# A change to a kernel

A Trainium2 kernel in Tile for eight cores. Each change is traced through the code before it is run; then its result is given, and at the end why.

## The inputs

From the reference program:

~~~python
D_MODEL = 1024
BATCH = 1
SEQ = 256
DEPTH = 1
DEC_BATCH = 1
DEC_SEQ = 512
PAST_LEN = 128
HEAD_DIM = 64
N_Q_HEADS = 8
N_KV_HEADS = 2
GQA_GROUP = N_Q_HEADS // N_KV_HEADS
ATTN_WIDTH = N_Q_HEADS * HEAD_DIM
KV_WIDTH = N_KV_HEADS * HEAD_DIM
WINDOW = 128
BLOCK = 128
ROPE_DIM = HEAD_DIM // 4
ROPE_THETA = 500000.0
HYENA_WIDTH = D_MODEL // 2
HYENA_ORDER = 2
SHORT_CONV = 3
FILTER_EMB = 33
FILTER_HIDDEN = 64
N_DIRS = 2
FILTER_OUT = N_DIRS * HYENA_ORDER * HYENA_WIDTH
DECAY_PCT_SHORT = 0.3
DECAY_PCT_LONG = 1.5
DECAY_TARGET = 1e-2
DECAY_SHIFT = 0.05
D_FF = 4 * D_MODEL
NORM_EPS = 1e-6
Q_END = ATTN_WIDTH
K_END = Q_END + KV_WIDTH
V_END = K_END + KV_WIDTH
HY_END = V_END + (HYENA_ORDER + 1) * HYENA_WIDTH
IN_PROJ_WIDTH = HY_END + 2 * D_MODEL
NEG_INF = -1e30
kernel_name = 'hybrid_swa_hyena_adaln_encoder'
~~~

The reference program's inputs, by name, type and shape, before any split over the cores:

~~~text
x_prompt: bfloat16 [1, 256, 1024]
x_sample: bfloat16 [1, 512, 1024]
c_prompt: bfloat16 [1, 1024]
c_sample: bfloat16 [1, 1024]
w_ada: bfloat16 [1, 1024, 6144]
b_ada: bfloat16 [1, 6144]
norm1_g: bfloat16 [1, 1024]
w_in: bfloat16 [1, 1024, 4352]
attn_sink: bfloat16 [1, 8]
conv_w: bfloat16 [1, 3, 1536]
conv_b: bfloat16 [1, 1536]
filt_w1: bfloat16 [1, 33, 64]
filt_b1: bfloat16 [1, 64]
filt_freq1: bfloat16 [1, 64]
filt_w2: bfloat16 [1, 64, 64]
filt_b2: bfloat16 [1, 64]
filt_freq2: bfloat16 [1, 64]
filt_w3: bfloat16 [1, 64, 2048]
hyena_bias: bfloat16 [1, 2, 512]
w_attn_o: bfloat16 [1, 512, 1024]
w_hyena_o: bfloat16 [1, 512, 1024]
w_out: bfloat16 [1, 1024, 1024]
norm2_g: bfloat16 [1, 1024]
w_up: bfloat16 [1, 1024, 4096]
w_down: bfloat16 [1, 4096, 1024]
w_ada_final: bfloat16 [1024, 2048]
b_ada_final: bfloat16 [2048]
final_g: bfloat16 [1024]
~~~

## The kernel

This version passes the check below.

~~~python
import math
from contextlib import ExitStack
import numpy as np
import ml_dtypes
from concourse import mybir, bass
from concourse.libnrt import PhysicalAddress, get_dma_mask_from_physical, logical_to_physical_core_id
FP = mybir.dt.float32
BF = mybir.dt.bfloat16
ACT = mybir.ActivationFunctionType
ALU = mybir.AluOpType
AX = mybir.AxisListType
ALLC = ("core_a", "core_b", "hbm")
G = [list(range(8))]
EPS = 1e-6
def bc(ap, dim, n):
    shp = list(ap.shape)
    shp[dim] = n
    return ap.broadcast_to(shp)
def input_shard_spec():
    return {
        "c_sample": (None, ALLC),
        "c_prompt": (None, ALLC),
        "w_ada": (None, ALLC, None),
        "w_ada_final": (ALLC, None),
        "w_up": (None, None, ALLC),
        "w_down": (None, ALLC, None),
    }
def _tables():
    bf = ml_dtypes.bfloat16
    perm = np.concatenate([np.arange(0, 512, 2), np.arange(1, 512, 2)])
    t = np.arange(512, dtype=np.float64)
    k = np.arange(512, dtype=np.float64) + 0.5
    ang = 2 * np.pi * np.outer(t, k) / 1024.0
    c, s = np.cos(ang), np.sin(ang)
    def part(a):
        return np.ascontiguousarray(a.reshape(4, 128, -1).transpose(1, 0, 2))
    fwd = np.stack([part(c[perm]), part(s[perm])], axis=1)
    inv = np.stack([part(c.T), part(s.T)], axis=1)
    def zfeat(L):
        tt = np.linspace(0.0, 1.0, L, dtype=np.float32)[:, None]
        w = (2.0 * math.pi * np.arange(L, dtype=np.float32)[:, None] / L).astype(np.float32)
        fr = np.linspace(1e-4, 15, 16, dtype=np.float32)[None, :]
        return np.concatenate([tt, np.cos(fr * w), -np.sin(fr * w)], axis=-1), tt
    z5, t5 = zfeat(512)
    z2, t2 = zfeat(256)
    z = np.concatenate([z5[perm], z2], 0).T.astype(np.float32)
    zh = z.astype(bf)
    z = np.concatenate([zh, (z - zh.astype(np.float32)).astype(bf)], 0)
    tt = np.concatenate([t5[perm], t2], 0)
    mx, mn = math.log(1e-2) / 0.3, math.log(1e-2) / 1.5
    deltas = np.abs(np.linspace(mn, mx, 512, dtype=np.float32))
    dec = np.exp(-tt * deltas[None, :]) + 0.05
    dec = dec.reshape(6, 128, 8, 64).transpose(1, 2, 0, 3)
    inv_freq = 500000.0 ** (-np.arange(8, dtype=np.float32) * 2.0 / 16)
    pos = np.concatenate([np.arange(512), np.arange(256)]).astype(np.float32)
    a = inv_freq[:, None] * pos[None, :]
    rope = np.stack([np.concatenate([np.cos(a), np.cos(a)], 0),
                     np.concatenate([-np.sin(a), np.sin(a)], 0)], 1)
    ident = np.eye(128, dtype=np.float32)
    qi = np.arange(128)[:, None]
    kj = np.arange(128)[None, :]
    mprev = np.where(kj >= qi, 0.0, -1e30)
    mnext = np.where(kj <= qi, 0.0, -1e30)
    swap = np.zeros((128, 128), np.float32)
    for b in (0, 64):
        for i in range(16):
            swap[b + (i + 8) % 16, b + i] = 1.0
    misc = np.concatenate([ident, mprev, mnext, swap], 1)
    return dict(fwd=fwd.astype(bf), inv=inv.astype(bf), z=z, dec=np.ascontiguousarray(dec).astype(bf),
                rope=rope.astype(bf), misc=misc.astype(bf))
def kernel(tc, ins, outs):
    nc = tc.nc
    T = _tables()
    d_fwd = nc.inline_tensor(T["fwd"], name="k_fwd")
    d_inv = nc.inline_tensor(T["inv"], name="k_inv")
    d_z = nc.inline_tensor(T["z"], name="k_z")
    d_dec = nc.inline_tensor(T["dec"], name="k_dec")
    d_rope = nc.inline_tensor(T["rope"], name="k_rope")
    d_misc = nc.inline_tensor(T["misc"], name="k_misc")
    V, A, P, PE, S = nc.vector, nc.scalar, nc.gpsimd, nc.tensor, nc.sync
    SEQ = ((0, 0, 512), (1, 512, 256))
    def after(inst, other):
        tc.add_manual_dep(inst.ins, other.ins.name, mybir.DependencyInfo(mybir.DependencyClass.Sync, mybir.DependencyReason.DATA))
    ET = mybir.EngineType
    with ExitStack() as top, ExitStack() as stack:
        top.enter_context(tc.manual_schedule(engines={ET.PE, ET.DVE, ET.Activation, ET.Pool, ET.SP}))
        sb = top.enter_context(tc.sbuf_pool(name="sb", bufs=1))
        wk = top.enter_context(tc.sbuf_pool(name="wk", bufs=2))
        pool1 = stack.enter_context(tc.sbuf_pool(name="ph1", bufs=1))
        px = stack.enter_context(tc.psum_pool(name="px", bufs=3))
        pt = stack.enter_context(tc.psum_pool(name="pt", bufs=2))
        pa_ = stack.enter_context(tc.psum_pool(name="pat", bufs=3))
        def st(shape, dt, name):
            return sb.tile(shape, dt, name=name)
        def s1(shape, dt, name):
            return pool1.tile(shape, dt, name=name)
        cT = st([128, 2], BF, "cT")
        wada = pool1.tile([128, 2048], BF, name="wada", tag="wa")
        xw = pool1.tile([128, 6, 1024], BF, name="xw", tag="xw")
        xin = [xw[:, i] for i in range(6)]
        misc = st([128, 512], BF, "misc")
        ident, mprev, mnext, swap = (misc[:, 128 * i:128 * i + 128] for i in range(4))
        vrow, vrow2 = st([64, 128], BF, "vrow"), st([32, 128], BF, "vrow2")
        zt = s1([66, 768], BF, "zt")
        fw1 = st([66, 64], BF, "fw1")
        fvec = st([64, 4], BF, "fvec")
        fw2 = st([64, 64], BF, "fw2")
        fw3 = st([64, 4, 64], BF, "fw3")
        dec = s1([128, 6, 64], BF, "dec")
        cvr = st([4, 3, 64], BF, "cvr")
        cbr = st([128, 3, 64], BF, "cbr")
        fwdT = s1([128, 2, 4, 512], BF, "fwdT")
        invT = s1([128, 2, 4, 512], BF, "invT")
        hbias = st([128, 2, 64], BF, "hbias")
        wA = s1([128, 8, 128], BF, "wA")
        wB = s1([128, 8, 128], BF, "wB")
        wC = s1([128, 8, 128], BF, "wC")
        wG = s1([128, 8, 256], BF, "wG")
        rope = s1([128, 2, 768], BF, "rope")
        sink = st([128, 1], BF, "sink")
        x96 = st([96, 1024], BF, "x96")
        wo = st([128, 8, 1024], BF, "wo")
        wout = st([128, 8, 1024], BF, "wout")
        def xload(i, E):
            src = ins["x_sample"][0][128 * i:128 * i + 128] if i < 4 else ins["x_prompt"][0][128 * (i - 4):128 * (i - 3)]
            return E.dma_start(out=xin[i], in_=src)
        S.dma_start(out=cT[:, 0:1], in_=ins["c_sample"].rearrange("o p -> p o"))
        xload(0, A)
        S.dma_start(out=cT[:, 1:2], in_=ins["c_prompt"].rearrange("o p -> p o"))
        xload(1, A)
        S.dma_start(out=misc[:], in_=d_misc[:, :])
        for i, nme in enumerate(["filt_b1", "filt_freq1", "filt_b2", "filt_freq2"]):
            P.dma_start(out=fvec[:, i:i + 1], in_=ins[nme].rearrange("o p -> p o"))
        xload(2, S)
        for r in (0, 33):
            P.dma_start(out=fw1[r:r + 33], in_=ins["filt_w1"][0])
        S.dma_start(out=wada[:], in_=ins["w_ada"][0][:, 0:2048])
        xload(3, S)
        S.dma_start(out=zt[:], in_=d_z[:, :])
        P.dma_start(out=vrow[0:48, :], in_=ins["b_ada"].rearrange("o (g p) -> (o g) p", p=128))
        P.dma_start(out=vrow[48:56, :], in_=ins["norm1_g"].rearrange("o (g p) -> (o g) p", p=128))
        pid = S.partition_id()
        kvh = S.snap(pid // 4)
        win = ins["w_in"][0].rearrange("(k p) n -> p k n", p=128)
        HY = 768
        gated = S.dma_start(out=wA[:, :, 0:64], in_=win[:, :, bass.ds(pid * 64 + HY, 64)])
        S.dma_start(out=wA[:, :, 64:128], in_=win[:, :, bass.ds(pid * 64 + HY + 1024, 64)])
        S.dma_start(out=fw2[:], in_=ins["filt_w2"][0])
        S.dma_start(out=wC[:, :, 0:64], in_=win[:, :, bass.ds(kvh * 64 + 640, 64)])
        S.dma_start(out=wC[:, :, 64:128], in_=win[:, :, bass.ds(pid * 64 + HY + 512, 64)])
        xload(4, S)
        xload(5, S)
        cw3 = ins["conv_w"][0].rearrange("t (g c) -> t g c", g=3)
        cb3 = ins["conv_b"].rearrange("o (g c) -> o g c", g=3)
        S.dma_start(out=cvr[0:3], in_=cw3[:, :, bass.ds(pid * 64, 64)])
        S.dma_start(out=cvr[3:4], in_=cb3[:, :, bass.ds(pid * 64, 64)])
        S.dma_start(out=fw3[:], in_=ins["filt_w3"][0].rearrange("h (g c) -> h g c", g=4)[:, :, bass.ds(pid * 64, 64)])
        S.dma_start(out=dec[:], in_=d_dec[:, bass.ds(pid, 1), :, :].rearrange("p o j c -> p (o j) c"))
        S.dma_start(out=wB[:, :, 0:64], in_=win[:, :, bass.ds(pid * 64, 64)])
        S.dma_start(out=wB[:, :, 64:128], in_=win[:, :, bass.ds(kvh * 64 + 512, 64)])
        S.dma_start(out=cbr[:], in_=bc(cb3[:, :, bass.ds(pid * 64, 64)], 0, 128))
        S.dma_start(out=hbias[:], in_=bc(ins["hyena_bias"][:, :, bass.ds(pid * 64, 64)], 0, 128))
        S.dma_start(out=fwdT[:, 1], in_=d_fwd[:, 1])
        S.dma_start(out=fwdT[:, 0], in_=d_fwd[:, 0])
        P.memset(rope[:, 0], 1.0)
        P.memset(rope[:, 1], 0.0)
        S.dma_start(out=rope[0:16], in_=d_rope[:, :, :])
        S.dma_start(out=rope[64:80], in_=d_rope[:, :, :])
        S.dma_start(out=sink[:], in_=bc(ins["attn_sink"][:, bass.ds(pid, 1)], 0, 128))
        S.dma_start(out=invT[:, 0], in_=d_inv[:, 0])
        S.dma_start(out=invT[:, 1], in_=d_inv[:, 1])
        S.dma_start(out=wG[:], in_=win[:, :, bass.ds(pid * 256 + 2304, 256)])
        S.dma_start(out=vrow2[0:8, :], in_=ins["norm2_g"].rearrange("o (g p) -> (o g) p", p=128))
        S.dma_start(out=vrow2[8:16, :], in_=ins["final_g"].rearrange("(g p) -> g p", p=128))
        S.dma_start(out=vrow2[16:32, :], in_=ins["b_ada_final"].rearrange("(g p) -> g p", p=128))
        epst = st([128, 1], FP, "epst")
        V.memset(epst[:], EPS)
        mhalf = st([128, 1], FP, "mhalf")
        V.memset(mhalf[:], -0.5)
        ones = st([128, 128], BF, "ones")
        V.memset(ones[:], 1.0)
        uA = s1([128, 772], BF, "uA")
        uC = s1([128, 772], BF, "uC")
        for u in (uA, uC):
            V.memset(u[:, 0:1], 0.0)
            V.memset(u[:, 513:515], 0.0)
            V.memset(u[:, 771:772], 0.0)
        warm = st([128, 1], FP, "warm")
        A.activation(warm[:], epst[:], ACT.Silu)
        m1a = st([128, 8, 32], FP, "m1a")
        m2a = s1([128, 8, 96], FP, "m2a")
        GT = st([128, 8, 2, 96], BF, "GT")
        AH = st([128, 8, 96], BF, "AH")
        cc = stack.enter_context(tc.collective(replica_groups=G, shared_outs=[m1a[:], m2a[:], GT[:], AH[:]], sems=5))
        sems = list(cc.sems)
        def send(cc, sem, dst, src, **kw):
            inc = cc.remote_dma_broadcast_einops(dst, src, remote_sem=sem, **kw)
            cc.wait_inc(sem, inc, acquire=[dst])
        AG = dict(repeat="R p f -> S p R f")
        A2A = dict(rearrange="R p S c -> S p R c")
        cs = st([128, 2], BF, "cs")
        def mods_send(w, n, al, sem, E):
            ps = pt.tile([128, n, 2], FP, name="mp", tag="t")
            for j in range(n):
                PE.matmul(ps[:, j], w[:, 128 * j:128 * j + 128], cs[:], start=True, stop=True)
            mine = st([128, 2 * n], FP, al.name + "m")
            cp = (V.tensor_copy if E is V else A.copy)(mine[:], ps[:].rearrange("p n c -> p (n c)"))
            send(cc, sem, al[:], mine[:], **AG)
            return cp
        def mods_sum(n, al):
            res = st([128, n, 2], FP, al.name + "s")
            V.tensor_reduce(res[:].rearrange("p n c -> p (n c)"), al[:].rearrange("p r f -> p f r"), AX.X, ALU.add)
            return res
        def bc2(ap):
            return bc(ap.unsqueeze(2), 2, 2)
        ssq = [st([128, 1], FP, f"ssq{i}") for i in range(6)]
        rs1 = [st([128, 1], FP, f"rs1{i}") for i in range(6)]
        xp = {}
        ssqh = st([128, 1], FP, "ssqh")
        def square(i, E, sl=slice(0, 1024), acc=None):
            sqj = wk.tile([128, 1024], BF, name="sqj", tag="sqj", bufs=2)
            acc = ssq[i] if acc is None else acc
            if E is V:
                V.scalar_tensor_tensor(sqj[:, sl], xin[i][:, sl], 1.0, xin[i][:, sl], ALU.mult, ALU.mult, accum_out=acc[:])
            else:
                A.activation(sqj[:, sl], xin[i][:, sl], ACT.Square, accum_out=acc[:])
        def scale_a(i):
            V.tensor_scalar(ssq[i][:], ssq[i][:], 1.0 / 1024, EPS, ALU.mult, ALU.add)
            P.tensor_tensor(rs1[i][:], ssq[i][:], mhalf[:], ALU.pow)
        def scale_b(i):
            V.tensor_scalar(xin[i], xin[i], rs1[i][:], None, ALU.mult)
        def flip(i):
            for k in range(8):
                o = xp[k // 2][:, k % 2, 128 * i:128 * i + 128] if i < 4 else xp[4 + k // 4][:, k % 4, 128 * (i - 4):128 * (i - 3)]
                PE.transpose(o, xin[i][:, 128 * k:128 * k + 128], ident)
        h = s1([128, 8, 768], BF, "h")
        def modulate(sq, k, E):
            t0, n = SEQ[sq][1:]
            src = xp[k // 2][:, k % 2, :] if sq == 0 else xp[4 + k // 4][:, k % 4, :]
            if E is V:
                V.tensor_scalar(h[:, k, t0:t0 + n], src, a1[:, k, sq:sq + 1], m1[:, k, sq:sq + 1], ALU.mult, ALU.add)
            else:
                A.activation(h[:, k, t0:t0 + n], src, ACT.Identity, scale=a1[:, k, sq:sq + 1], bias=m1[:, k, sq:sq + 1])
        MAGIC = 12582912.0
        HV = (slice(0, 384), slice(384, 768))
        fu = s1([64, 768], FP, "fu")
        fr = s1([64, 768], FP, "fr")
        def fpre(pairs):
            res = []
            for sl in HV:
                ps = pa_.tile([64, 384], FP, name="fp", tag="a")
                for i, (lhs, rhs) in enumerate(pairs):
                    PE.matmul(ps[:], lhs, rhs[:, sl], start=(i == 0), stop=(i == len(pairs) - 1))
                res.append(ps)
            return res
        def farg(ps, bi):
            for sl, p in zip(HV, ps):
                A.activation(fu[:, sl], p[:], ACT.Identity, scale=fs[:, bi + 1:bi + 2], bias=fb[:, bi:bi + 1])
        def fred(hv=HV, E=V):
            for sl in hv:
                E.tensor_scalar(fr[:, sl], fu[:, sl], MAGIC, MAGIC, ALU.add, ALU.subtract)
                E.tensor_tensor(fu[:, sl], fu[:, sl], fr[:, sl], ALU.subtract)
        def fsin(o, hv=HV):
            for sl in hv:
                A.activation(o[:, sl], fu[:, sl], ACT.Sin, scale=2 * math.pi * (1 - 2e-7))
        def proj(w, sq, order=range(8), late=False):
            t0, n = SEQ[sq][1:]
            ps = (pa_ if late else pt).tile([128, 512], FP, name="pj", tag="a" if late else "t")
            for i, k in enumerate(order):
                PE.matmul(ps[:, 0:n], w[:, k], h[:, k, t0:t0 + n], start=(i == 0), stop=(i == 7))
            return ps[:, 0:n]
        A.activation(cs[:], cT[:], ACT.Silu)
        square(0, A)
        square(1, V)
        scale_a(0)
        scale_a(1)
        square(2, A)
        hot = pt.tile([128, 512], FP, name="hot", tag="t")
        for b in range(4):
            xp[b] = (px if b < 3 else pa_).tile([128, 2, 512], BF, name="xpa", tag="x" if b < 3 else "a")
        for _ in range(6):
            PE.matmul(hot[:], ident, misc[:], start=True, stop=True)
        scale_b(0)
        scale_a(2)
        scale_b(1)
        cp = mods_send(wada, 16, m1a, sems[0], V)
        after(gated, cp)
        flip(0)
        flip(1)
        fvf = st([64, 4], FP, "fvf")
        V.tensor_copy(fvf[:], fvec[:])
        fs = st([64, 4], FP, "fs")
        V.tensor_scalar(fs[:], fvf[:], 1.0 / (2 * math.pi), None, ALU.mult)
        fb = st([64, 4], FP, "fb")
        V.tensor_tensor(fb[:, 0:3], fvf[:, 0:3], fs[:, 1:4], ALU.mult)
        square(3, A, slice(0, 512))
        square(3, V, slice(512, 1024), ssqh)
        scale_b(2)
        f1 = fpre([(fw1[:], zt)])
        flip(2)
        V.tensor_tensor(ssq[3][:], ssq[3][:], ssqh[:], ALU.add)
        scale_a(3)
        farg(f1, 0)
        vp = pt.tile([128, 56], BF, name="vp", tag="t")
        PE.transpose(vp[:], vrow[0:56, :], ident[0:56, 0:56])
        vec = st([128, 88], FP, "vec")
        m1 = mods_sum(16, m1a)
        scale_b(3)
        V.tensor_copy(vec[:, 0:56], vp[:])
        flip(3)
        h1 = s1([64, 768], FP, "fh1")
        fred(HV[:1], P)
        V.tensor_tensor(m1[:], m1[:], bc2(vec[:, 0:16]), ALU.add)
        a1 = st([128, 8, 2], FP, "a1")
        V.scalar_tensor_tensor(a1[:], m1[:, 8:16], 1.0, bc2(vec[:, 48:56]), ALU.add, ALU.mult)
        h1h = s1([64, 768], BF, "h1h")
        h1l = s1([64, 768], BF, "h1l")
        KO = (2, 0, 3, 1, 4, 5, 6, 7)
        for k in KO:
            modulate(0, k, A if k in (0, 1, 6) else V)
        pA0 = proj(wA, 0, KO)
        cvp = pa_.tile([128, 8], BF, name="cvp", tag="a")
        PE.transpose(cvp[0:64, 0:4], cvr[:, 0, :], ident[0:4, 0:4])
        PE.transpose(cvp[64:128, 0:4], cvr[:, 2, :], ident[0:4, 0:4])
        PE.transpose(cvp[:, 4:8], cvr[:, 0:2, :].rearrange("t g c -> t (g c)"), ident[0:4, 0:4])
        pC0 = proj(wC, 0)
        square(5, A)
        fred(HV[1:], V)
        square(4, V)
        scale_a(4)
        scale_a(5)
        cv = st([128, 8], FP, "cv")
        V.tensor_copy(cv[:], cvp[:])
        w3pm = s1([64, 2, 128], BF, "w3pm")
        f3 = fw3[:].rearrange("h (d o) c -> h d (o c)", d=2)
        V.tensor_tensor(w3pm[:, 0], f3[:, 0], f3[:, 1], ALU.add)
        V.tensor_tensor(w3pm[:, 1], f3[:, 0], f3[:, 1], ALU.subtract)
        for hv in HV:
            fsin(h1, (hv,))
            fsin(h1h, (hv,))
            V.tensor_tensor(h1l[:, hv], h1[:, hv], h1h[:, hv], ALU.subtract)
        A.copy(uA[:, 1:513], pA0)
        scale_b(4)
        scale_b(5)
        f2 = fpre([(fw2[:], h1h), (fw2[:], h1l)])
        A.copy(uC[:, 1:513], pC0)
        farg(f2, 2)
        for b in range(2):
            xp[4 + b] = px.tile([128, 4, 256], BF, name="xpb", tag="x")
        flip(4)
        flip(5)
        dg = s1([128, 3, 128], BF, "dg")
        for i in range(3):
            V.tensor_scalar(dg[:, i], ident, cv[:, i:i + 1], None, ALU.mult)
        fred()
        h2f = s1([64, 768], BF, "fh2")
        KP = (0, 4, 1, 5, 2, 6, 3, 7)
        for k in KP:
            modulate(1, k, V if k > 3 else A)
        fsin(h2f)
        pB0 = proj(wB, 0)
        uB = s1([128, 768], BF, "uB")
        A.copy(uB[:, 0:512], pB0)
        A.activation(warm[0:64], h2f[:, 0:1], ACT.Exp)
        ah = st([128, 8, 96], BF, "ah")
        cC = s1([128, 770], BF, "cC")
        pr = slice(64, 128)
        def conv_c(a, n):
            d = cC[pr, a:a + n]
            A.activation(d, uC[pr, a + 1:a + 1 + n], ACT.Identity, scale=cv[pr, 5:6], bias=cv[pr, 7:8])
            V.scalar_tensor_tensor(d, uC[pr, a:a + n], cv[pr, 4:5], d, ALU.mult, ALU.add)
            V.scalar_tensor_tensor(d, uC[pr, a + 2:a + 2 + n], cv[pr, 6:7], d, ALU.mult, ALU.add)
        taps = pool1.tile([128, 6, 256], BF, name="taps", tag="wa")
        def tap(j2):
            ps = pa_.tile([128, 2, 256], FP, name="tp", tag="a")
            for jj in range(2):
                j = 2 * j2 + jj
                PE.matmul(ps[:, jj], h2f[:, 128 * j:128 * j + 128], w3pm[:].rearrange("h a b -> h (a b)"), start=True, stop=True)
            V.tensor_tensor(taps[:, 2 * j2:2 * j2 + 2].rearrange("p j (g c) -> p j g c", c=64),
                            ps[:].rearrange("p j (g c) -> p j g c", c=64),
                            bc(dec[:, 2 * j2:2 * j2 + 2].unsqueeze(2), 2, 4), ALU.mult)
        xv = s1([128, 6, 128], BF, "xv")
        def conv_mm(js):
            xvp = px.tile([128, 4, 128], FP, name="xvp", tag="x")
            a, b_ = js[0], js[-1] + 1
            for j in js:
                for i in range(3):
                    b = 256 * (j % 2) + j // 2 + i if j < 4 else 514 + 128 * (j - 4) + i
                    src = uA[:, b:b + 256 - j // 2:2] if j < 4 else uA[:, b:b + 128]
                    PE.matmul(xvp[:, j - a], src, dg[:, i], start=(i == 0), stop=(i == 2))
            V.tensor_tensor(xv[:, a:b_].rearrange("p j (g c) -> p j g c", g=2), xvp[:, 0:b_ - a].rearrange("p j (g c) -> p j g c", g=2),
                            bc(cbr[:, 0:3:2, :].unsqueeze(1), 1, b_ - a), ALU.add)
        hb = [wk.tile([128, 128], FP, name="hb", tag="hb") for _ in range(2)]
        for i, N in enumerate((1024, 512)):
            V.tensor_scalar(hb[i][:], hbias[:].rearrange("p o c -> p (o c)"), 2.0 / N, None, ALU.mult)
        for j2 in range(3):
            tap(j2)
        conv_mm(range(4))
        pA1 = proj(wA, 1, KP)
        A.copy(uA[:, 515:771], pA1)
        conv_c(0, 512)
        pC1 = proj(wC, 1)
        A.copy(uC[:, 515:771], pC1)
        pB1 = proj(wB, 1)
        A.copy(uB[:, 512:768], pB1)
        sink_f = st([128, 1], FP, "sinkf")
        nsink = st([128, 1], FP, "nsink")
        V.tensor_copy(sink_f[:], sink[:])
        V.tensor_scalar(nsink[:], sink_f[:], -1.0, None, ALU.mult)
        O = [st([96, 7, 512], BF, f"O{i}") for i in range(2)]
        for o in O:
            P.memset(o[:], 0.0)
        wad2 = pool1.tile([128, 6144], BF, name="wad2", tag="xw")
        S.dma_start(out=wad2[:, 0:2048], in_=ins["w_ada"][0][:, 2048:4096])
        S.dma_start(out=wad2[:, 2048:4096], in_=ins["w_ada"][0][:, 4096:6144])
        S.dma_start(out=wad2[:, 4096:6144], in_=ins["w_ada_final"][:, :])
        S.dma_start(out=wo[0:64], in_=ins["w_attn_o"][0].rearrange("(r p) n -> p r n", p=64))
        S.dma_start(out=wo[64:128], in_=ins["w_hyena_o"][0].rearrange("(r p) n -> p r n", p=64))
        S.dma_start(out=x96[0:64, :], in_=ins["x_sample"][0][bass.ds(pid * 64, 64), :])
        S.dma_start(out=x96[64:96, :], in_=ins["x_prompt"][0][bass.ds(pid * 32, 32), :])
        wout_l = []
        for i in range(2):
            wout_l.append(S.dma_start(out=wout[:, 4 * i:4 * i + 4], in_=ins["w_out"][0][512 * i:512 * i + 512].rearrange("(k p) n -> p k n", p=128)))
        spec = s1([128, 2, 6, 128], BF, "spec")
        def spectra(s0, nj, nk, j0, k0, N):
            for cs_ in (1, 0):
                ps = px.tile([128, 512], FP, name="sp", tag="x")
                for kc in range(nk):
                    for j in range(nj):
                        PE.matmul(ps[:, 128 * kc:128 * kc + 128], fwdT[:, cs_, j, 128 * kc:128 * kc + 128],
                                  taps[:, j0 + j, 128 * cs_:128 * cs_ + 128], start=(j == 0), stop=(j == nj - 1))
                src = ps[:, 0:128 * nk].rearrange("p (k c) -> p k c", c=128)
                if cs_:
                    A.activation(spec[:, 1, k0:k0 + nk], src, ACT.Copy, scale=2.0 / N)
                else:
                    V.scalar_tensor_tensor(spec[:, 0, k0:k0 + nk], src, 2.0 / N, bc(hb[s0][:].unsqueeze(1), 1, nk), ALU.mult, ALU.add)
        def forward(rhs):
            U = []
            for c_ in range(2):
                u = px.tile([128, 6, 64], FP, name="U", tag="x")
                for kc in range(6):
                    nj, j0, kk = (4, 0, kc) if kc < 4 else (2, 4, kc - 4)
                    for j in range(nj):
                        PE.matmul(u[:, kc], fwdT[:, c_, j, 128 * kk:128 * kk + 128], rhs(j0 + j),
                                  start=(j == 0), stop=(j == nj - 1))
                U.append(u)
            return U
        def multiply(U, o):
            t1 = wk.tile([128, 2, 6, 64], BF, name="t1", tag="t1")
            t2 = wk.tile([128, 2, 6, 64], BF, name="t2", tag="t2")
            Y = wk.tile([128, 2, 6, 64], BF, name="Y", tag="Y")
            for c_ in range(2):
                V.tensor_tensor(t1[:, c_], U[c_][:], spec[:, 0, :, 64 * o:64 * o + 64], ALU.mult)
                V.tensor_tensor(t2[:, c_], U[c_][:], spec[:, 1, :, 64 * o:64 * o + 64], ALU.mult)
            V.tensor_tensor(Y[:, 0], t1[:, 0], t2[:, 1], ALU.subtract)
            V.tensor_tensor(Y[:, 1], t1[:, 1], t2[:, 0], ALU.add)
            return Y
        qT = s1([64, 768], BF, "qT")
        kT = s1([64, 768], BF, "kT")
        swt = s1([128, 768], BF, "swt")
        def swap_mm(sq):
            t0, n = SEQ[sq][1:]
            sw = pt.tile([128, 512], FP, name="sw", tag="t")
            PE.matmul(sw[:, 0:n], swap, uB[:, t0:t0 + n], start=True, stop=True)
            return sw[:, 0:n]
        def rotate(sq, sw):
            t0, n = SEQ[sq][1:]
            sl = slice(t0, t0 + n)
            V.tensor_tensor(swt[:, sl], sw, rope[:, 1, sl], ALU.mult)
            V.tensor_tensor(uB[:, sl], uB[:, sl], rope[:, 0, sl], ALU.mult)
            V.tensor_tensor(qT[:, sl], uB[0:64, sl], swt[0:64, sl], ALU.add)
            V.tensor_tensor(kT[:, sl], uB[64:128, sl], swt[64:128, sl], ALU.add)
        att = {}
        def blocks_of(i):
            lo, hi = (0, 4) if i < 4 else (4, 6)
            return [b for b in (i - 1, i, i + 1) if lo <= b < hi]
        def att_m(i):
            bl = blocks_of(i)
            sc = pa_.tile([128, 512], FP, name="sc", tag="a")
            first = True
            for bi, b in enumerate(bl):
                if b != i:
                    PE.matmul(sc[:, 128 * bi:128 * bi + 128], ident, mprev if b < i else mnext, start=first, stop=False)
                    first = False
            att[i] = sc
        def att_a(i):
            bl = blocks_of(i)
            w = 128 * len(bl)
            sc = att[i]
            for bi, b in enumerate(bl):
                PE.matmul(sc[:, 128 * bi:128 * bi + 128], qT[:, 128 * i:128 * i + 128], kT[:, 128 * b:128 * b + 128],
                          start=False, stop=(bi == len(bl) - 1))
            mx = wk.tile([128, 1], FP, name="mx", tag="mx", bufs=4)
            V.tensor_reduce(mx[:], sc[:, 0:w], AX.X, ALU.max)
            nm = wk.tile([128, 1], FP, name="nm", tag="nm", bufs=4)
            V.tensor_scalar(nm[:], mx[:], -0.125, nsink[:], ALU.mult, ALU.min)
            e = wk.tile([128, 384], BF, name="e", tag="e", bufs=4)
            esum = wk.tile([128, 1], FP, name="esum", tag="esum", bufs=4)
            A.activation(e[:, 0:w], sc[:, 0:w], ACT.Exp, bias=nm[:], scale=0.125, accum_out=esum[:])
            es = wk.tile([128, 1], FP, name="es", tag="es", bufs=4)
            A.activation(es[:], nm[:], ACT.Exp, bias=sink_f[:])
            att[i] = (sc, e, es, esum, bl, w)
        def att_b(i):
            sc, e, es, esum, bl, w = att[i]
            V.tensor_tensor(es[:], es[:], esum[:], ALU.add)
            V.reciprocal(es[:], es[:])
            V.tensor_scalar(e[:, 0:w], e[:, 0:w], es[:], None, ALU.mult)
        def att_c(i):
            sc, e, es, esum, bl, w = att[i]
            ep = sc[:].bitcast(BF)[:, 0:384]
            for bi in range(len(bl)):
                PE.transpose(ep[:, 128 * bi:128 * bi + 128], e[:, 128 * bi:128 * bi + 128], ident)
            eT = wk.tile([128, 384], BF, name="eT", tag="eT", bufs=4)
            A.copy(eT[:, 0:w], ep[:, 0:w])
            att[i] += (eT,)
        def att_d(i):
            sc, e, es, esum, bl, w, eT = att[i]
            oc = sc[0:64, 384:512]
            for bi, b in enumerate(bl):
                PE.matmul(oc, vT[:, b], eT[:, 128 * bi:128 * bi + 128], start=(bi == 0), stop=(bi == len(bl) - 1))
            if i < 4:
                A.copy(ah[0:64, 2 * i:2 * i + 2, 0:64], oc.rearrange("p (s c) -> p s c", c=64))
            else:
                A.copy(ah[0:64, 4 * (i - 4):4 * (i - 3), 64:96], oc.rearrange("p (s c) -> p s c", c=32))
        gt = [wk.tile([128, 8, 96], BF, name="g", tag="g") for _ in range(2)]
        def gate(q, sq):
            gate_act(q, sq, proj(wG[:, :, 128 * q:128 * q + 128], sq, late=(q, sq) == (1, 0)))
        def gate_act(q, sq, ps):
            CSq = (slice(0, 64), slice(64, 96))[sq]
            A.activation(gt[q][:, :, CSq], ps.rearrange("p (s c) -> p s c", s=8), ACT.Tanh, scale=0.5)
        def gate_send(q):
            ts = V.tensor_scalar(gt[q][:], gt[q][:], 0.5, 0.5, ALU.mult, ALU.add)
            send(cc, sems[3 + q], GT[:, :, q], gt[q][:], **A2A)
            return ts
        vT = s1([128, 6, 64], BF, "vT")
        def flip_v(js):
            vtp = pa_.tile([128, 4, 64], BF, name="vtp", tag="a")
            for i, j in enumerate(js):
                b = 1 + 128 * j if j < 4 else 515 + 128 * (j - 4)
                PE.transpose(vtp[:, i], uC[0:64, b:b + 128], ident[0:64, 0:64])
            A.copy(vT[:, js[0]:js[-1] + 1], vtp[:, 0:len(js)])
        flip_v(range(4))
        sw0 = swap_mm(0)
        flip_v(range(4, 6))
        rotate(0, sw0)
        spectra(0, 4, 4, 0, 0, 1024)
        conv_mm(range(4, 6))
        conv_c(514, 256)
        sw1 = swap_mm(1)
        rotate(1, sw1)
        spectra(1, 2, 2, 4, 4, 512)
        vp2 = pt.tile([128, 32], BF, name="vp2", tag="t")
        PE.transpose(vp2[:], vrow2[:], ident[0:32, 0:32])
        U0 = forward(lambda j: xv[:, j, 64:128])
        Y0 = multiply(U0, 0)
        V.tensor_copy(vec[:, 56:88], vp2[:])
        for i in range(3):
            att_m(i)
        for i in range(3):
            att_a(i)
        gate(0, 1)
        yp = px.tile([128, 6, 64], FP, name="yp", tag="x")
        for j in range(6):
            cols = slice(256 * (j % 2) + (j // 2 if j < 4 else 0), 256 * (j % 2) + 256, 2)
            ks = [(c_, kc) for kc in range(4 if j < 4 else 2) for c_ in range(2)]
            for i, (c_, kc) in enumerate(ks):
                PE.matmul(yp[:, j], invT[:, c_, kc, cols], Y0[:, c_, kc if j < 4 else kc + 4], start=(i == 0), stop=(i == len(ks) - 1))
        z1 = s1([128, 6, 64], BF, "z1")
        V.tensor_tensor(z1[:], yp[:], xv[:, :, 0:64], ALU.mult)
        cp2 = mods_send(wad2, 48, m2a, sems[1], A)
        after(wout_l[1], cp2)
        att_b(0)
        att_b(1)
        att_b(2)
        U1 = forward(lambda j: z1[:, j])
        Y1 = multiply(U1, 1)
        att_c(0)
        att_c(1)
        att_c(2)
        att_d(0)
        att_d(1)
        att_d(2)
        for i in range(3, 6):
            att_m(i)
        for i in range(3, 6):
            att_a(i)
        zp = [px.tile([128, 512], FP, name="zp", tag="x") for _ in range(2)]
        for i in range(8):
            PE.matmul(zp[0][64:128, :], Y1[:, i % 2, i // 2], invT[:, i % 2, i // 2, :], start=(i == 0), stop=(i == 7))
        for i in range(4):
            PE.matmul(zp[1][64:128, 0:256], Y1[:, i % 2, 4 + i // 2], invT[:, i % 2, i // 2, 0:512:2], start=(i == 0), stop=(i == 3))
        att_b(3)
        att_b(4)
        att_b(5)
        g11 = proj(wG[:, :, 128:256], 1)
        att_c(3)
        att_c(4)
        att_c(5)
        gate_act(1, 1, g11)
        V.tensor_tensor(ah[64:128, :, 0:64], zp[0][64:128, :].rearrange("p (s c) -> p s c", c=64),
                        cC[64:128, 0:512].rearrange("p (s c) -> p s c", c=64), ALU.mult)
        V.tensor_tensor(ah[64:128, :, 64:96], zp[1][64:128, 0:256].rearrange("p (s c) -> p s c", c=32),
                        cC[64:128, 514:770].rearrange("p (s c) -> p s c", c=32), ALU.mult)
        m2 = mods_sum(48, m2a)
        V.tensor_tensor(m2[:, 0:32], m2[:, 0:32], bc2(vec[:, 16:48]), ALU.add)
        V.tensor_tensor(m2[:, 32:48], m2[:, 32:48], bc2(vec[:, 72:88]), ALU.add)
        for o, gcol in ((16, 56), (40, 64)):
            V.tensor_scalar(m2[:, o:o + 8], m2[:, o:o + 8], 1.0, None, ALU.add)
            V.tensor_tensor(m2[:, o:o + 8], m2[:, o:o + 8], bc2(vec[:, gcol:gcol + 8]), ALU.mult)
        m2b = st([128, 48, 2], BF, "m2b")
        V.tensor_copy(m2b[:], m2[:])
        mga = st([128, 8, 2], FP, "mga")
        V.tensor_tensor(mga[:], m2[:, 0:8], m2[:, 16:24], ALU.mult)
        mk = st([2, 4], FP, "mk")
        V.tensor_scalar(mk[:, 0:2], ident[0:2, 0:2], 1.0 / 1024, None, ALU.mult)
        V.tensor_scalar(mk[:, 2:4], ident[0:2, 0:2], EPS, None, ALU.mult)
        def table(src, name):
            t = st([128, 8, 96], FP, name)
            A.copy(t[:, :, 0:64], bc(src[:, :, 0:1], 2, 64))
            A.copy(t[:, :, 64:96], bc(src[:, :, 1:2], 2, 32))
            return t
        g00 = proj(wG[:, :, 0:128], 0)
        att_d(3)
        att_d(4)
        att_d(5)
        gate_act(0, 0, g00)
        send(cc, sems[2], AH[:], ah[:], **A2A)
        gate_send(0)
        xrp = pa_.tile([128, 8, 96], BF, name="xrp", tag="a")
        for k in range(8):
            PE.transpose(xrp[:, k], x96[:, 128 * k:128 * k + 128], ident[0:96, 0:96])
        xT = st([128, 8, 96], FP, "xT")
        gate(1, 0)
        V.tensor_copy(xT[:], xrp[:])
        gl = gate_send(1)
        A.activation(warm[0:64], gt[1][0:64, 0, 95:96], ACT.Sqrt)
        tA2 = table(m2[:, 16:24], "tA2")
        tGA = table(mga, "tGA")
        brow = st([2, 512], BF, "brow")
        shrow = st([2, 1024], BF, "shrow")
        bcol = st([128, 4, 2], BF, "bcol")
        stack.close()
        pool3 = stack.enter_context(tc.sbuf_pool(name="ph3", bufs=1, reuse_waits="tile"))
        p4 = stack.enter_context(tc.psum_pool(name="p4", bufs=4))
        p2 = stack.enter_context(tc.psum_pool(name="p2", bufs=2))
        pq = stack.enter_context(tc.psum_pool(name="pq", bufs=2))
        def s3(shape, dt, name):
            return pool3.tile(shape, dt, name=name)
        wup = s3([128, 8, 512], BF, "wup")
        wup_l = S.dma_start(out=wup[:], in_=ins["w_up"][0].rearrange("(k p) n -> p k n", p=128))
        after(wup_l, gl)
        wdn = s3([128, 4, 1024], BF, "wdn")
        wdn_l = S.dma_start(out=wdn[:], in_=ins["w_down"][0].rearrange("(k p) n -> p k n", p=128))
        H2 = [s3([128, 8, n, 96], BF, f"H2{i}") for i, n in enumerate((1, 1, 2, 2, 2))]
        HK = ((0, 0), (1, 0), (2, 0), (2, 1), (3, 0), (3, 1), (4, 0), (4, 1))
        stdA = s3([2, 8, 96], BF, "stdA")
        Ds = [s3([128, 8, 2, 64], BF, f"Ds{i}") for i in range(4)]
        Dp = [s3([128, 8, n, 32], BF, f"Dp{n}") for n in (5, 3)]
        shared = H2 + [stdA] + Ds + Dp + O
        cc = stack.enter_context(tc.collective(replica_groups=G, shared_outs=[t[:] for t in shared], sems=16))
        sems = list(cc.sems)
        def rows(dst, cols):
            rp = pq.tile([2, 512], FP, name="rp", tag="q")
            for m in range(4):
                PE.matmul(rp[:, 128 * m:128 * m + 128], cols(m), ident, start=True, stop=True)
            A.copy(dst, rp[:])
        GTv = GT[:].rearrange("p r q c -> p (r q) c")
        mgb = []
        for hf in range(2):
            pa = p4.tile([128, 4, 96], FP, name="pa", tag="s")
            ph = p4.tile([128, 4, 96], FP, name="ph", tag="s")
            for mm in range(4):
                m = 4 * hf + mm
                for r in range(8):
                    for ps, p0 in ((pa, 0), (ph, 64)):
                        PE.matmul(ps[:, mm], wo[p0:p0 + 64, r, 128 * m:128 * m + 128], AH[p0:p0 + 64, r], start=(r == 0), stop=(r == 7))
            mg = s3([128, 4, 96], BF, f"mg{hf}")
            mg2 = s3([128, 4, 96], BF, f"mh{hf}")
            mb = s3([128, 4, 96], BF, f"mb{hf}")
            V.tensor_tensor(mg[:], pa[:], GTv[:, 4 * hf:4 * hf + 4], ALU.mult)
            V.tensor_tensor(mg2[:], ph[:], GTv[:, 8 + 4 * hf:12 + 4 * hf], ALU.mult)
            V.tensor_tensor(mb[:], mg[:], mg2[:], ALU.add)
            mgb.append(mb)
        XA = st([128, 8, 96], FP, "XA")
        V.tensor_tensor(XA[:], xT[:], tA2[:], ALU.mult)
        tG1 = table(m2[:, 0:8], "tG1")
        for hf in range(2):
            rows(shrow[:, 512 * hf:512 * hf + 512], lambda m: m2b[:, 32 + 4 * hf + m])
        po = [p2.tile([128, 2, 96], FP, name="po", tag="p") for _ in range(2)]
        po += [p4.tile([128, 2, 96], FP, name="po", tag="s") for _ in range(2)]
        for m in range(8):
            for k in range(4):
                PE.matmul(po[m // 2][:, m % 2], wout[:, k, 128 * m:128 * m + 128], mgb[0][:, k], start=(k == 0 and m % 2 == 0), stop=False)
        x2 = s3([128, 8, 96], FP, "x2")
        pos = s3([128, 8, 96], FP, "pos")
        for c in range(4):
            for m in (2 * c, 2 * c + 1):
                for k in range(4, 8):
                    PE.matmul(po[c][:, m % 2], wout[:, k, 128 * m:128 * m + 128], mgb[1][:, k - 4], start=False, stop=(k == 7 and m % 2 == 1))
            sl = slice(2 * c, 2 * c + 2)
            ga = wk.tile([128, 2, 96], FP, name="ga", tag="ga")
            V.tensor_tensor(ga[:], po[c][:], tGA[:, sl], ALU.mult)
            A.copy(pos[:, sl], po[c][:])
            xa = s3([128, 2, 96], BF, f"xa{c}")
            if c == 0:
                for i in range(2):
                    V.tensor_tensor(xa[:, i], ga[:, i], XA[:, i], ALU.add)
                    send(cc, sems[i], H2[i][:, :, 0], xa[:, i], **AG)
            else:
                last = V.tensor_tensor(xa[:], ga[:], XA[:, sl], ALU.add)
                send(cc, sems[c + 1], H2[c + 1][:].rearrange("p r k c -> p r (k c)"), xa[:].rearrange("p k c -> p (k c)"), **AG)
        bps = pq.tile([128, 4, 2], FP, name="bps", tag="q")
        for m in range(4):
            for k in range(8):
                PE.matmul(bps[:, m], wup[:, k, 128 * m:128 * m + 128], m2b[:, 8 + k], start=(k == 0), stop=(k == 7))
        V.tensor_copy(bcol[:], bps[:])
        after(wdn_l, last)
        sq2 = s3([128, 8, 96], BF, "sq2")
        for sl in (slice(0, 4), slice(4, 8)):
            V.tensor_tensor(x2[:, sl], pos[:, sl], tG1[:, sl], ALU.mult)
            V.tensor_tensor(x2[:, sl], x2[:, sl], xT[:, sl], ALU.add)
            A.activation(sq2[:, sl], x2[:, sl], ACT.Square)
        dgF = s3([128, 8, 2, 128], BF, "dgF")
        for m in range(8):
            P.tensor_tensor(dgF[:, m], bc(ident.unsqueeze(1), 1, 2), bc(m2[:, 40 + m].unsqueeze(2), 2, 128), ALU.mult)
        us = [p4.tile([128, 512], FP, name="us", tag="s") for _ in range(4)]
        up = [p2.tile([128, 2, 256], FP, name="upp", tag="p") for _ in range(2)]
        def up_mm(k, m, sq, stop=False):
            h_, o = HK[k]
            w = wup[:, k, 128 * m:128 * m + 128]
            if sq == 0:
                PE.matmul(us[m][:], w, H2[h_][:, :, o, 0:64], start=(k == 0), stop=stop)
            else:
                PE.matmul(up[m // 2][:, m % 2], w, H2[h_][:, :, o, 64:96], start=(k == 0 and m % 2 == 0), stop=stop)
        def up_step(k):
            for m in range(4):
                for sq in range(2):
                    up_mm(k, m, sq)
        for k in range(3):
            up_step(k)
        ss = pq.tile([128, 96], FP, name="ss", tag="q")
        for k in range(8):
            PE.matmul(ss[:], ones[:], sq2[:, k], start=(k == 0), stop=(k == 7))
        CS = (slice(0, 64), slice(64, 96))
        std = s3([2, 96], BF, "std")
        for sq in range(2):
            A.activation(std[:, CS[sq]], ss[0:2, CS[sq]], ACT.Sqrt, scale=mk[:, sq:sq + 1], bias=mk[:, 2 + sq:3 + sq])
        send(cc, sems[5], stdA[:], std[:], **AG)
        r2 = s3([128, 96], FP, "r2")
        V.tensor_scalar(r2[:], ss[:], 1.0 / 1024, EPS, ALU.mult, ALU.add)
        V.tensor_tensor(x2[:], x2[:], bc(r2[:].unsqueeze(1), 1, 8), ALU.mult)
        x2b = s3([128, 8, 96], BF, "x2b")
        V.tensor_copy(x2b[:], x2[:])
        ed = s3([1, 96], BF, "ed")
        V.scalar_tensor_tensor(ed[:], r2[0:1], 1024.0 * EPS, r2[0:1], ALU.mult, ALU.mult)
        up_step(3)
        rows(brow[:], lambda m: bcol[:, m])
        for k in range(4, 6):
            up_step(k)
        for sq in range(2):
            for m in range(4):
                o = us[m][:] if sq == 0 else up[m // 2][:, m % 2]
                PE.matmul(o, brow[:, 128 * m:128 * m + 128], stdA[:, :, CS[sq]], start=False, stop=False)
        up_step(6)
        act = s3([128, 4, 768], BF, "act")
        ra = [s3([128, 512], BF, f"ra{m}") for m in range(6)]
        for m in range(4):
            up_mm(7, m, 0, True)
            if m:
                A.activation(ra[m][:], us[m][:], ACT.Relu)
            else:
                V.tensor_scalar(ra[m][:], us[m][:], 0.0, None, ALU.max)
            V.tensor_tensor(act[:, m, 0:512], ra[m][:], ra[m][:], ALU.mult)
        for m in range(4):
            up_mm(7, m, 1, m % 2 == 1)
        for j in range(2):
            A.activation(ra[4 + j][:].rearrange("p (a c) -> p a c", a=2), up[j][:], ACT.Relu)
            r_ = ra[4 + j][:].rearrange("p (a c) -> p a c", a=2)
            V.tensor_tensor(act[:, 2 * j:2 * j + 2, 512:768], r_, r_, ALU.mult)
        xf = s3([128, 8, 96], BF, "xf")
        NT = (64, 32)
        PM = (0, 5, 8)
        def span(sq, c):
            return (2 * c, 2 * c + 2) if sq == 0 else PM[c:c + 2]
        def down(sq, c, D, sem, then={}):
            t0, n, nt = SEQ[sq][1], SEQ[sq][2], NT[sq]
            lo, hi = span(sq, c)
            dm = pool3.tile([128, 8, hi - lo, nt], BF, name=f"dm{sq}{c}", tag=f"dm{hi - lo}", bufs=4 if sq == 0 else 1)
            for m in range(lo, hi):
                mm = m - lo
                if sq == 0:
                    ps = p4.tile([128, 512], FP, name="dn", tag="s")
                else:
                    ps = p4.tile([128, 256], FP, name="dnp", tag="s")
                for k in (0, 1, 2, 3):
                    PE.matmul(ps[:], wdn[:, k, 128 * m:128 * m + 128], act[:, k, t0:t0 + n], start=(k == 0), stop=(k == 3))
                A.activation(dm[:, :, mm], ps[:].rearrange("p (s c) -> p s c", c=nt), ACT.Copy, scale=m2[:, 24 + m, sq:sq + 1])
                for f in then.get(m, ()):
                    f()
            send(cc, sem, D[:].rearrange("p r m c -> p r (m c)"), dm[:].rearrange("p s m c -> p s (m c)"), **A2A)
        sq3 = {0: [], 1: []}
        qsum = {}
        def total(sq, c, D):
            nt, cs_ = NT[sq], CS[sq]
            lo, hi = span(sq, c)
            sl, nm = slice(lo, hi), hi - lo
            q = s3([128, nm, nt], BF, f"q{sq}{c}")
            if sq == 0:
                s = s3([128, nm, nt], FP, f"s{sq}{c}")
                V.tensor_reduce(s[:], D[:].rearrange("p r m c -> p m c r"), AX.X, ALU.add)
                V.tensor_tensor(s[:], s[:], x2[:, sl, cs_], ALU.add)
                src = s[:]
            else:
                sp = p2.tile([128, nm, nt], FP, name="sp", tag="p")
                PE.matmul(sp[:], ident, x2b[:, sl, cs_], start=True, stop=False)
                for r in range(8):
                    PE.matmul(sp[:], ident, D[:, r], start=False, stop=(r == 7))
                src = sp[:]
            if sq == 0 and c < 3:
                V.tensor_copy(xf[:, sl, cs_], src)
                P.tensor_tensor(q[:], src, src, ALU.mult)
                if c:
                    P.tensor_tensor(q[:], q[:], qsum[0], ALU.add)
                qsum[0] = q[:]
            elif sq == 0:
                V.tensor_tensor(q[:], src, src, ALU.mult)
                V.tensor_copy(xf[:, sl, cs_], src)
            else:
                A.activation(q[:], src, ACT.Square)
                V.tensor_copy(xf[:, sl, cs_], src)
            if sq or c > 1:
                for mm in range(nm):
                    sq3[sq].append(q[:, mm])
        def sums(sq, js, n):
            for j in js:
                PE.matmul(fss[sq], sq3[sq][j], ones[:, 0:1], start=(j == 0), stop=(j == n - 1))
                PE.matmul(fst[sq], ones[:, 0:NT[sq]], sq3[sq][j], start=(j == 0), stop=(j == n - 1))
                if j == 0:
                    PE.matmul(fss[sq], ed[:, CS[sq]], ones[0:1, 0:1], start=False, stop=False)
                    PE.matmul(fst[sq], ones[0:1, 0:NT[sq]], ed[:, CS[sq]], start=False, stop=False)
        yo = s3([96, 1024], BF, "yo")
        r3 = s3([96, 1], FP, "r3")
        def to_first(sq, late):
            pr = CS[sq]
            for arm in tc.SwitchCoreId([ET.Pool], n=256):
                rank = arm.logical % 8
                phys = [logical_to_physical_core_id(arm.logical - rank + r, arm.node_id_4) for r in range(8)]
                masks = [get_dma_mask_from_physical(p, phys[0]) for p in phys]
                pa = PhysicalAddress.from_phys(phys[0])
                if rank:
                    for i in range(2):
                        cc.remote_dma(O[i][pr, rank - 1], yo[pr, 512 * i:512 * i + 512], remote_sem=sems[12 + 2 * sq + i],
                                      pid=pa.pnc, routing_id=pa.rid, dma_engine_mask=masks[rank])
                else:
                    for q in late:
                        for i in range(2):
                            cc.wait_inc(sems[12 + 2 * q + i], sum(bin(m).count("1") for m in masks[1:]), acquire=[O[i][CS[q]]])
        yts = {}
        def turn(sq, ms):
            pr, cs_ = CS[sq], CS[sq]
            for m in ms:
                if m % 4 == 0:
                    yts[sq, m // 4] = p4.tile([96, 512], FP, name="yt", tag="s")
                yt = yts[sq, m // 4]
                PE.matmul(yt[pr, 128 * (m % 4):128 * (m % 4) + 128], xf[:, m, cs_], dgF[:, m, sq], start=(m % 4 == 0), stop=False)
        srs = {}
        def roots(sq):
            nt, pr = NT[sq], CS[sq]
            srs[sq] = s3([2, nt], BF, f"sr{sq}")
            A.activation(srs[sq][:], fst[sq][0:2], ACT.Sqrt, scale=mk[:, sq:sq + 1])
            A.activation(r3[pr], fss[sq], ACT.Sqrt, scale=1.0 / 1024)
            V.reciprocal(r3[pr], r3[pr])
        def finish(sq):
            nt, cs_ = NT[sq], CS[sq]
            pr = CS[sq]
            sr = srs[sq]
            for hf in range(2):
                PE.matmul(yts[sq, hf][pr], sr[:], shrow[:, 512 * hf:512 * hf + 512], start=False, stop=True)
            A.activation(yo[pr, 0:512], yts[sq, 0][pr], ACT.Copy, scale=r3[pr])
            V.tensor_scalar(yo[pr, 512:1024], yts[sq, 1][pr], r3[pr], None, ALU.mult)
        def store(sq, out):
            pr, nt = CS[sq], NT[sq]
            ov = out[0].rearrange("(r j) n -> j r n", j=nt)
            S.dma_start(out=out[0][0:nt], in_=yo[pr])
            for i in range(2):
                S.dma_start(out=ov[:, 1:8, 512 * i:512 * i + 512], in_=O[i][pr])
        fs_ = [pq.tile([128, 512], FP, name="fss", tag="q") for _ in range(2)]
        fss = [fs_[0][0:64, 0:1], fs_[1][64:96, 0:1]]
        fst = [fs_[1][0:64, 64:128], fs_[0][0:32, 64:96]]
        for c in range(4):
            down(0, c, Ds[c], sems[6 + c])
        for c in range(3):
            total(0, c, Ds[c])
        down(1, 0, Dp[0], sems[10])
        total(0, 3, Ds[3])
        down(1, 1, Dp[1], sems[11])
        sums(0, range(4), 4)
        roots(0)
        turn(0, range(8))
        finish(0)
        to_first(0, (0,))
        total(1, 0, Dp[0])
        total(1, 1, Dp[1])
        sums(1, range(5), 8)
        turn(1, range(5))
        sums(1, range(5, 8), 8)
        roots(1)
        turn(1, range(5, 8))
        finish(1)
        to_first(1, (1,))
        with tc.If(pid == 0):
            store(0, outs[1])
            store(1, outs[0])
~~~

## The check

Each version is built for the chip and then run in the instruction-level simulator with its race detector on. The run must end, and the outputs must be finite and agree with the reference within bounds. A version can fail by a data race, a semaphore race, a deadlock, NaN or inf, wrong values, a read of memory that it has not written, or a refusal by the build. The simulator fills memory that was never written with NaN and refuses most reads of bytes that still belong to an earlier tile. Tile gives a tile its slot at its first write; tiles of one tag take their slots in the order in which the code first writes them, while other ready work may be reordered; a deadlock over slots is found when the kernel is built.

## Change 1, to the kernel above

~~~diff
--- before.py
+++ after.py
@@ -263,12 +263,14 @@
         def fsin(o, hv=HV):
             for sl in hv:
                 A.activation(o[:, sl], fu[:, sl], ACT.Sin, scale=2 * math.pi * (1 - 2e-7))
-        def proj(w, sq, order=range(8), late=False):
+        def proj(w, sq, order=range(8), ps=None, late=False):
             t0, n = SEQ[sq][1:]
-            ps = (pa_ if late else pt).tile([128, 512], FP, name="pj", tag="a" if late else "t")
-            for i, k in enumerate(order):
-                PE.matmul(ps[:, 0:n], w[:, k], h[:, k, t0:t0 + n], start=(i == 0), stop=(i == 7))
-            return ps[:, 0:n]
+            new = ps is None
+            if new:
+                ps = (pa_ if late else pt).tile([128, 512], FP, name="pj", tag="a" if late else "t")[:, 0:n]
+            for k in order:
+                PE.matmul(ps, w[:, k], h[:, k, t0:t0 + n], start=(new and k == order[0]), stop=(k == order[-1] and (len(order) == 8 or not new)))
+            return ps
         A.activation(cs[:], cT[:], ACT.Silu)
         square(0, A)
         square(1, V)
@@ -559,6 +561,7 @@
         for i in range(3):
             att_a(i)
         gate(0, 1)
+        gate(1, 1)
         yp = px.tile([128, 6, 64], FP, name="yp", tag="x")
         for j in range(6):
             cols = slice(256 * (j % 2) + (j // 2 if j < 4 else 0), 256 * (j % 2) + 256, 2)
@@ -592,11 +595,10 @@
         att_b(3)
         att_b(4)
         att_b(5)
-        g11 = proj(wG[:, :, 128:256], 1)
+        g00 = proj(wG[:, :, 0:128], 0, range(4))
         att_c(3)
         att_c(4)
         att_c(5)
-        gate_act(1, 1, g11)
         V.tensor_tensor(ah[64:128, :, 0:64], zp[0][64:128, :].rearrange("p (s c) -> p s c", c=64),
                         cC[64:128, 0:512].rearrange("p (s c) -> p s c", c=64), ALU.mult)
         V.tensor_tensor(ah[64:128, :, 64:96], zp[1][64:128, 0:256].rearrange("p (s c) -> p s c", c=32),
@@ -619,7 +621,7 @@
             A.copy(t[:, :, 0:64], bc(src[:, :, 0:1], 2, 64))
             A.copy(t[:, :, 64:96], bc(src[:, :, 1:2], 2, 32))
             return t
-        g00 = proj(wG[:, :, 0:128], 0)
+        proj(wG[:, :, 0:128], 0, range(4, 8), g00)
         att_d(3)
         att_d(4)
         att_d(5)
~~~

### Trace

1. The hunks, in the diff's order:
   - `proj` gains a `ps=None` parameter before `late`. It allocates only when `ps` is None, slices the tile at once, and computes `start` and `stop` from `order`.
   - `gate(1, 1)` is added after `gate(0, 1)`. It touches one `pt` tile of tag "t", `wG[:, :, 128:256]`, `h[:, :, 512:768]` and `gt[1][:, :, 64:96]`.
   - `g11 = proj(...)` after `att_b(5)` becomes `g00 = proj(wG[:, :, 0:128], 0, range(4))`, and `gate_act(1, 1, g11)` goes.
   - The later full `g00` projection becomes `proj(wG[:, :, 0:128], 0, range(4, 8), g00)`, with its result discarded.

2. Do any callers bind the new positional slot wrongly? Besides the two new calls for `g00`, the calls are `proj(wA, 0, KO)`, `proj(wC, 0)`, `proj(wB, 0)`, `proj(wA, 1, KP)`, `proj(wC, 1)`, `proj(wB, 1)`, and in `gate`, `proj(wG[...], sq, late=(q, sq) == (1, 0))`. None passes a fourth positional argument except the new second half, which passes `g00`. `late` goes by keyword. The binding is right.

3. Flags for the full-length callers. With KO = (2,0,3,1,4,5,6,7), `new` is True and `order[0]` is 2, so the first trip k=2 has start True. A middle trip, k=1, has both False. The last, k=7, has `k == order[-1]` and `len(order) == 8`, so stop is True. KP begins at 0 and ends at 7. `range(8)[0]` and `range(8)[-1]` are 0 and 7. No k repeats, so start fires once. These groups equal the old ones.

4. Flags for the split group. First half, `range(4)`: k=0 start True, k=1 and 2 neither, k=3 equals `order[-1]`, but `len(order)` is 4 and `new` is True, so stop is False. Second half, `range(4, 8)` with `ps=g00`: `new` is False, so start is False throughout; k=7 gives stop True. That makes eight matmuls, k=0..7 once each, all on `wG[:, :, 0:128][:, k]` and `h[:, k, 0:512]`. In the second call t0, n = 0, 512 again, and `ps` is the same [128, 512] AP. The sum over 1024 input rows is whole.

5. Could something clear the bits of g00's bank between the halves? The Trainium skill's PSUM page says a first matmul's flag clears the bits of the whole 2 KiB bank over the quadrants it writes, so a second starting group in that bank would turn the addition into an overwrite. 512 fp32 is exactly one bank, so `g00` owns its bank alone. The PE instructions in between are `att_c(3)`, `att_c(4)` and `att_c(5)`, whose transposes write `sc[:].bitcast(BF)`, in tiles of pool `pa_` tag "a". The rest down to the second half is V and A work (`m2`, `mga`, `mk`, and `table`, which is only defined there). No `pt` tile is first written between the halves. The partial sum survives.

6. Could the slot of `g00` be handed on before its second half or its reader? The later tag "t" tiles must be listed. After `att_d(5)` comes `gate_act(0, 0, g00)`, then `xrp` in `pa_` and `gate(1, 0)` with `late` True, also in `pa_`. So no "t" tile follows `g00` before `stack.close()`. The later `p4`, `p2` and `pq` pools come after all accessors in code, and the read by `gate_act(0, 0, g00)` is an access of the same tile. It holds its slot.

7. Slots of tag "t", two buffers, around the added gate: sw0, sw1, vp2, pj for (0,1), pj for (1,1), mp of 48x2 fp32 (384 bytes), g00. Say vp2 in slot 0 and pj(0,1) in slot 1. pj(1,1) needs slot 0: its reader is `V.tensor_copy(vec[:, 56:88], vp2[:])`, written before `att_m(0)`. mp needs slot 1, freed by the Tanh of `gate_act(0, 1)`. g00 needs slot 0, freed by the Tanh of `gate_act(1, 1)`.

8. Is there a cycle among those waits? On ScalarE the order is the Exps of `att_a(0..2)`, Tanh (0,1), Tanh (1,1), then `A.copy` of mp in `mods_send(wad2, 48, m2a, sems[1], A)`. Tanh (1,1) waits only for PE's pj(1,1), which comes after pj(0,1) on PE and depends on vp2's copy on VectorE. That copy follows `multiply(U0, 0)`, whose `U0` PE wrote in `forward` before. The mp copy waits for PE matmuls that wait for Tanh (0,1), earlier on ScalarE. Every edge points backward in the written order, so no ring forms.

9. Who writes what `gate(1, 1)` reads? `h[:, k, 512:768]` comes from `modulate(1, k, ...)` over KP, before `pB0`; the neighbouring `gate(0, 1)` reads the same columns. `wG` comes from one DMA of all 256 columns, `pid * 256 + 2304`. The moving operand is 256 columns, and the output [128, 256] rearranges into 8 by 32, matching `gt[1][:, :, 64:96]`. The engine forms are those of a matmul from SBUF to PSUM and an activation from PSUM to SBUF.

10. `gt` slots: `gt = [wk.tile(... tag="g") for _ in range(2)]` has bufs 2. First writes are now `gt[0]` at gate (0,1) and `gt[1]` at gate (1,1), two slots and two tiles. The remaining columns 0:64 of `gt[0]` come from `gate_act(0, 0, g00)` before `gate_send(0)`; those of `gt[1]` from `gate(1, 0)` before `gate_send(1)`. `gate_send(1)` scales all 96 columns after both writes, so each is scaled once. `warm` reads column 95 after `gate_send(1)`. All bytes are written before being read.

11. Does the removed `gate_act(1, 1, g11)` carry away a wait? It ordered only gt[1]'s columns and freed a "t" slot; the dependence now arises from the moved call. `after(wout_l[1], cp2)` still names the copy of mp, and `after(wup_l, gl)` names `gate_send(1)`. The wad2 loads were queued on `S` before `wout_l[1]`, so mp's input does not depend on the gated load. No semaphore or send order changes: `sems[1]`, `sems[2]`, `sems[3]`, `sems[4]` remain in that order.

12. Bank conflicts: Tanh (1,1) reads its own bank while PE goes on to `yp` in `px` and mp in the other `pt` slot. Tile's dependence on the tile covers reuse. No shared bank is left unordered.

13. Forecast. The riskiest access is the second half of `g00`, added onto a group left open across `att_c(3..5)`; it is closed by `start=(new and k == order[0])` being False there and by no "t" tile coming between. No fault was met, so the version should pass with unchanged values.

Verdict before the run: it passes the check (chance of passing: 93 in 100).

### Result

The version passed the check.

## Why change 1 passed

A near version read memory that it had not written, or went out of bounds:

~~~text
concourse.bass_interp.WorkerFailure: Worker process crashed during simulation: 1 (exit code 1), 2 (exit code 1), 3 (exit code 1), 4 (exit code 1), 5 (exit code 1), 6 (exit code 1), 7 (exit code 1)
Worker 1 raised RuntimeError: Attempt to read data for psum tensor pj_349 (id: 10) accessed memory that's potentially conflicting with
- mp_253 (line 203, id: 6)
(The other workers' errors are in this exception's `raised`, and on stderr.)
~~~

From that version to this one:

~~~diff
--- before.py
+++ after.py
@@ -266,8 +266,9 @@
         def proj(w, sq, order=range(8), ps=None, late=False):
             t0, n = SEQ[sq][1:]
-            if ps is None:
+            new = ps is None
+            if new:
                 ps = (pa_ if late else pt).tile([128, 512], FP, name="pj", tag="a" if late else "t")[:, 0:n]
             for k in order:
-                PE.matmul(ps, w[:, k], h[:, k, t0:t0 + n], start=(k == order[0] and order[0] == 0), stop=(k == order[-1] and order[-1] == 7))
+                PE.matmul(ps, w[:, k], h[:, k, t0:t0 + n], start=(new and k == order[0]), stop=(k == order[-1] and (len(order) == 8 or not new)))
             return ps
         A.activation(cs[:], cT[:], ACT.Silu)
~~~

The easiest place to break was `start` in the rewritten `proj`, because `proj` now serves full groups in any order as well as a group split in two. `start=(new and k == order[0])` fires once per fresh tile whatever `order` begins with, and never in the second half, which is handed `g00`.

The near version tested `order[0] == 0`. That also serves the split, but `KO = (2, 0, 3, 1, 4, 5, 6, 7)` begins with 2, so `pA0 = proj(wA, 0, KO)` had no starting matmul at all. `KP`, `range(8)` and `range(4)` begin with 0; `range(4, 8)` must not start.

By the Trainium skill's PSUM page, a matmul without `first_mm` adds to what lies there where the bit is set. Tag "t" has two buffers, first written as `hot`, `mp`, `vp`, `pj`, so pA0 inherits the slot of `mp`. The message says just that: a read for `pj_349` meets bytes of `mp_253`. The pair of tiles is named; pA0's start is the only flag on which the two versions differ, so `pj_349` is pA0's tile.

For the split, `g00` fills a whole bank, only the transposes of `att_c(3)` to `att_c(5)`, in `pa_` tiles, run on PE between its halves, and no later "t" tile is allocated. On a chip the near version would by that page add onto stale `mp` sums only in the two columns of the last `mp` matmul, since each `mp` matmul starts and so clears the bank's other bits, and overwrite elsewhere; not run.

The trace in hindsight. The forecast was right. Step 3 decided it: it ran KO and found `start` at k=2, the very trip the near version lost. Steps 4 to 6 closed the split group: start once, nothing clearing the bank, slot held to `gate_act(0, 0, g00)`. The pass settles, for the simulator, the doubts of steps 7 and 8 over the two "t" slots and of step 12 over banks. No step rested on left-out lines.

When a matmul helper is changed to split an accumulation group, run its start flag for every contraction order its callers pass, above all one that does not begin with 0, and check that each fresh PSUM tile that holds one accumulation group gets exactly one start.
